# A change to a kernel

A Trainium2 kernel in Tile for eight cores. Each change is traced through the code before it is run; then its result is given, and at the end why.

## The inputs

From the reference program:

~~~python
D_MODEL = 1024
BATCH = 1
SEQ = 256
DEPTH = 1
DEC_BATCH = 1
DEC_SEQ = 2048
PAST_LEN = 128
D_MIX = D_MODEL
HEAD_DIM = 64
N_Q_HEADS = (D_MIX // 2) // HEAD_DIM
N_KV_HEADS = 2
Q_PER_KV = N_Q_HEADS // N_KV_HEADS
D_ATTN = N_Q_HEADS * HEAD_DIM
D_KV = N_KV_HEADS * HEAD_DIM
D_LRU = D_MIX - D_ATTN
N_LRU_BLOCKS = 8
LRU_BLOCK = D_LRU // N_LRU_BLOCKS
LRU_C = 8.0
CONV_W = 4
CONV_PAD = (2, 1)
D_IN = D_ATTN + 2 * D_KV + 2 * D_LRU
D_FF = 4 * D_MODEL
GRID_W = 64
ROPE_HALF = HEAD_DIM // 2
ROPE_THETA = 10000.0
Q_BLOCK = 128
EPS = 1e-6
kernel_name = "hymba_rglru_axial_gqa_encoder"
_drawn_inputs = setup_float32
def setup_float32(seed: int = 0) -> dict:
    key = jax.random.key(0)
    ks = jax.random.split(key, 20)
    f32 = jnp.float32
    def nrm(k, shape, scale):
        return jax.random.normal(k, shape, f32) * scale
    a0 = jax.random.uniform(ks[12], (DEPTH, 2, D_LRU), f32, minval=0.9, maxval=0.999)
    return {
        "x_prompt": nrm(ks[0], (BATCH, SEQ, D_MODEL), 1.0),
        "x_sample": nrm(ks[1], (DEC_BATCH, DEC_SEQ, D_MODEL), 1.0),
        "norm_mix_g": 1.0 + nrm(ks[2], (DEPTH, D_MODEL), 0.02),
        "w_in": nrm(ks[3], (DEPTH, D_MODEL, D_IN), D_MODEL ** -0.5),
        "q_norm_g": 1.0 + nrm(ks[4], (DEPTH, HEAD_DIM), 0.02),
        "k_norm_g": 1.0 + nrm(ks[5], (DEPTH, HEAD_DIM), 0.02),
        "conv_w": nrm(ks[6], (DEPTH, CONV_W, D_LRU), CONV_W ** -0.5),
        "conv_b": nrm(ks[7], (DEPTH, D_LRU), 0.01),
        "lru_wa": nrm(ks[8], (DEPTH, 2, N_LRU_BLOCKS, LRU_BLOCK, LRU_BLOCK), LRU_BLOCK ** -0.5),
        "lru_ba": nrm(ks[9], (DEPTH, 2, D_LRU), 0.01),
        "lru_wx": nrm(ks[10], (DEPTH, 2, N_LRU_BLOCKS, LRU_BLOCK, LRU_BLOCK), LRU_BLOCK ** -0.5),
        "lru_bx": nrm(ks[11], (DEPTH, 2, D_LRU), 0.01),
        "lru_lambda": jnp.log(a0) - jnp.log1p(-a0),
        "w_out": nrm(ks[13], (DEPTH, D_MIX, D_MODEL), D_MIX ** -0.5),
        "norm_mlp_g": 1.0 + nrm(ks[14], (DEPTH, D_MODEL), 0.02),
        "w_up": nrm(ks[15], (DEPTH, D_MODEL, D_FF), D_MODEL ** -0.5),
        "w_down": nrm(ks[16], (DEPTH, D_FF, D_MODEL), D_FF ** -0.5),
        "norm_final_g": 1.0 + nrm(ks[17], (D_MODEL,), 0.02),
    }
def setup_float32(seed=0):
    import zlib
    import numpy as np
    out = dict(_drawn_inputs(seed))
    spreads = {}
    factors = {'norm_mix_g': 4.647,
     'q_norm_g': 8.0,
     'k_norm_g': 8.0,
     'lru_ba': 36.691,
     'lru_bx': 33.948,
     'norm_mlp_g': 10.885,
     'norm_final_g': 8.213,
     'conv_b': 6.241}
    for name, (base, spread) in spreads.items():
        noise = np.random.default_rng([zlib.crc32(name.encode()), seed]).standard_normal(out[name].shape)
        drawn = base * np.exp(spread * noise) if base else spread * noise
        out[name] = __import__('jax').numpy.asarray(drawn.astype(out[name].dtype))
    for name, factor in factors.items():
        out[name] = (out[name] * factor).astype(out[name].dtype)
    return out
def setup_inputs():
    return {k: jnp.asarray(v).astype(jnp.bfloat16) for k, v in setup_float32(0).items()}
~~~

## The kernel

This version passes the check below. Parts that the changes do not touch are left out, as marked.

~~~python
import numpy as np
import ml_dtypes
import concourse.bass as bass
import concourse.tile as tile
from concourse import mybir
BF = mybir.dt.bfloat16
F32 = mybir.dt.float32
ALU = mybir.AluOpType
AF = mybir.ActivationFunctionType
X = mybir.AxisListType.X
ALL8 = ("core_a", "core_b", "hbm")
GROUPS = [list(range(8))]
EPS = 1e-6
GC0 = 0.7978845608028654
GC1 = 0.044715
def input_shard_spec():
    return {
# ... lines 18 to 20 left out
        "conv_b": (None, ALL8),
# ... lines 22 to 27 left out
def _rope_tables():
    inv = (10000.0 ** (-np.arange(0, 32, 2, dtype=np.float32) / 32)).astype(np.float32)
    cos = np.zeros((8, 128, 3, 64), np.float32)
    sin = np.zeros((8, 128, 3, 64), np.float32)
    for core in range(8):
        for a in range(3):
            t = np.arange(128)
            pos = core * 256 + a * 128 + t if a < 2 else core * 32 + t % 32
            ar = (pos // 64).astype(np.float32)[:, None] * inv
            ac = (pos % 64).astype(np.float32)[:, None] * inv
            cos[core, :, a] = np.concatenate([np.cos(ar), np.cos(ar), np.cos(ac), np.cos(ac)], 1)
            sin[core, :, a] = np.concatenate([-np.sin(ar), np.sin(ar), -np.sin(ac), np.sin(ac)], 1)
    return np.concatenate([cos.reshape(8, 128, 192), sin.reshape(8, 128, 192)], 2)
def kernel(tc, ins, outs):
    nc = tc.nc
    bf = ml_dtypes.bfloat16
    rope_d = nc.inline_tensor(_rope_tables(), name="rope_tab")
    eye_d = nc.inline_tensor(np.eye(128, dtype=np.float32).astype(bf), name="eye_tab")
    msk = np.zeros((128, 2, 128), np.float32)
# ... lines 47 to 55 stand in the diff
    w_dn = ins["w_down"][0]
    xs_d = ins["x_sample"][0]
    xp_d = ins["x_prompt"][0]
    MP = tc.sbuf_pool(name="mem", bufs=1)
    M = MP.__enter__()
    p_sp = tc.psum_pool(name="p_sp", bufs=3, reuse_waits="tile")
    PSP = p_sp.__enter__()
    p_mm = tc.psum_pool(name="p_mm", bufs=1, reuse_waits="tile")
    PMM = p_mm.__enter__()
    def sp_t(dt=F32, n=1024):
        return PSP.tile([128, n], dt, name="sp", tag="sp")
    def mm_t(dt=F32, n=512):
        return PMM.tile([128, n], dt, name="mm", tag="mm")
    def acc_t():
        return PMM.tile([128, 512], F32, name="acc", tag="acc")
    K = 1024
    class Region:
        def __init__(self, lo, hi):
            self.lo, self.hi, self.cur = lo, hi, lo
        def __call__(self, name, shape, dt):
            nb = int(np.prod(shape[1:])) * (2 if dt == BF else 4)
            nb = (nb + 31) // 32 * 32
            o = self.cur
            self.cur += nb
            assert self.cur <= self.hi, (name, self.cur, self.hi)
            return M.tile(shape, dt, name=name, offset=o)
    W1 = Region(0, 64 * K)
    W2 = Region(64 * K, 80 * K)
    W3 = Region(80 * K, 144 * K)
    R = Region(144 * K, 207 * K)
    TOP = R
# ... lines 87 to 93 stand in the diff
    ones = R("ones", [128, 128], BF)
    xq = R("xq", [128, 256], BF)
    catA = [R("catA%d" % a, [128, 4, 128], BF) for a in range(2)]
    catP = R("catP", [128, 4, 32], BF)
    catR = R("catR", [128, 4, 288], BF)
    mpad = R("mpad", [128, 128], BF)
    x1a = R("x1a", [128, 1024], F32)
# ... lines 101 to 112 left out
    kvg = R("kvg", [128, 8, 548], BF)
    vpg = R("vpg", [128, 2, 130], BF)
    qT = [R("qT%d" % a, [128, 4, 128], BF) for a in range(2)]
    qTp = R("qTp", [128, 128], BF)
    pts = [R("pt%d" % i, [128, 2, 2, 256], BF) for i in range(2)]
    augs = [R("aug%d" % i, [128, 2, 128], BF) for i in range(2)]
    orow = [R("orow%d" % i, [128, 2, 2, 64], BF) for i in range(2)]
    mxs = [R("mx%d" % i, [128, 32], F32) for i in range(2)]
    late1 = R.cur
    win_q = W1("win_q", [128, 8, 512], BF)
    win_y = W1("win_y", [128, 8, 512], BF)
    win_kv = W1("win_kv", [128, 8, 256], BF)
    win_xb = [W1("win_xb%d" % i, [128, 4, 512], BF) for i in range(2)]
    xpr = W1("xpr", [128, 1024], BF)
    rope = W1("rope", [128, 2, 3, 64], F32)
    cosg = W1("cosg", [128, 2, 2, 3, 64], F32)
    gqk = W1("gqk", [128, 2, 64], BF)
# ... lines 130 to 136 stand in the diff
    junk = W1("junk", [128, 1024], BF)
    diag = W1("diag", [128, 3, 128], F32)
    onesf = W1("onesf", [128, 128], F32)
    qtmp = [[W2("qt%d%d" % (i, j), [128, 512], F32) for j in range(4)] for i in range(2)]
    ktmp = [W3("kt%d" % j, [128, 384], F32) for j in range(4)]
    krow = W3("krow", [128, 3, 128], BF)
    xbs = W3("xbs", [128, 4, 288], BF)
    gy = W3("gy", [128, 4, 288], BF)
    recr = W3("recr", [128, 4, 288], BF)
    xpd = W3("xpd", [128, 2308], BF)
    xcb = W3("xcb", [128, 2304], BF)
    thr = W3("thr", [128, 2304], F32)
    thi = W3("thi", [128, 2304], F32)
    ev = W3("ev", [128, 2304], F32)
    hbt = W3("hbt", [128, 2304], BF)
    hs = W3("hs", [64, 2304], BF)
    vec = W3("vec", [128, 8], BF)
    vecf = W3("vecf", [128, 8], F32)
    sp_ = W3("sp_", [128, 16], F32)
    wraw = W3("wraw", [128, 2, 64], BF)
    wab = W3("wab", [128, 128], BF)
    wxb = W3("wxb", [128, 128], BF)
# ... lines 159 to 189 stand in the diff
    nc.vector.memset(kvs[:, 288:548], 1.0)
    nc.vector.memset(vps[:], 1.0)
    nc.vector.memset(mpad[:], 0.0)
# ... lines 193 to 264 stand in the diff
    nc.vector.tensor_copy(kvs[:, 0:288], tk[:, 0:288])
    with tc.collective(replica_groups=GROUPS, shared_outs=[kvg[:], vpg[:]], sems=1, stream="kv") as cc:
        (r,) = cc.sems
# ... lines 268 to 294 stand in the diff
        nc.vector.tensor_copy(wxb[sl, sl], wraw[sl, 1, :])
# ... lines 296 to 372 stand in the diff
        mp3 = mpad[:].rearrange("p (g c) -> p g c", g=2)[:, :, 0:2]
# ... lines 374 to 380 stand in the diff
        for k2 in range(2):
            for g in range(2):
                sl = slice(64 * g, 64 * g + 64)
                nc.tensor.matmul(sp[:, 512 * g + 256 * k2:512 * g + 256 * k2 + 256], kvg[sl, kk, 128 * k2:128 * k2 + 128], qT[a][sl, 2 * cp:2 * cp + 2, :], start=True, stop=False)
            for g in range(2):
                sl = slice(64 * g, 64 * g + 64)
                nc.tensor.matmul(sp[:, 512 * g + 256 * k2:512 * g + 256 * k2 + 256], ones[sl, :], augs[u % 2][sl], start=False, stop=True)
        pt = pts[kk % 2]
        nc.scalar.activation(pt[:].rearrange("p g k f -> p (g k f)"), sp[:], AF.Exp)
        return pt
    def pv(u, kk, pt, acc):
        for k2 in range(2):
            for g in range(2):
                for c in range(2):
# ... lines 395 to 498 stand in the diff
        t = M.tile([128, 2, 1024], BF, name="wdn%d" % f, offset=80 * K + 4 * K * f)
        nc.sync.dma_start(out=t[:], in_=wdn_r[:, 2 * f:2 * f + 2, :])
        wdn.append(t)
    RL = Region(late0, 207 * K)
    aTB = RL("aTB", [128, 32, 128], BF)
    x1b = RL("x1b", [128, 1024], F32)
    h2b = RL("h2b", [128, 1024], BF)
# ... lines 506 to 509 left out
    nf = ins["norm_final_g"]
    nf = nf[:] if not isinstance(nf, bass.AP) else nf
    nc.sync.dma_start(out=gfl[:], in_=nf.partition_broadcast(128))
    for j in range(4):
        nc.sync.dma_start(out=gfq[32 * j:32 * j + 32, :], in_=nf[256 * j:256 * j + 256].partition_broadcast(32))
    def rnorm(xt, nfree, g, out, col, combine, jk_):
        s = small[:, col:col + 1]
        nc.scalar.activation(jk_, xt, AF.Square, accum_out=s)
        if combine:
            p = mm_t()
            nc.tensor.matmul(p[:, 0:1], cmod[:], s, start=True, stop=True)
            s = p[:, 0:1]
        nc.vector.tensor_scalar(small[:, col + 1:col + 2], s, 1.0 / 1024, EPS, op0=ALU.mult, op1=ALU.add)
        nc.gpsimd.tensor_tensor(small[:, col + 1:col + 2], small[:, col + 1:col + 2], mhalf[:, 0:1], op=ALU.pow)
        nc.vector.scalar_tensor_tensor(out, xt, small[:, col + 1:col + 2], g, op0=ALU.mult, op1=ALU.mult)
    x1 = [x1a, x1b]
    h2 = [h2a, h2b]
    def wo(k, h0, n):
        return (woutA if k < 4 else woutL)[:, k % 4, h0:h0 + n]
    def w_out_sample(a):
        p = sp_t()
        for k in (0, 1, 2, 3, 4, 5, 6, 7):
            lh = catA[a][:, k, :] if k < 4 else catR[:, k - 4, 128 * a:128 * a + 128]
            for h in range(2):
                nc.tensor.matmul(p[:, 512 * h:512 * h + 512], lh, wo(k, 512 * h, 512), start=(k == 0), stop=(k == 7))
        nc.vector.tensor_tensor(x1[a][:], p[:], xs[a][:], op=ALU.add)
        rnorm(x1[a][:], 1024, gml[:], h2[a][:], 48 + 2 * a, False, h2[a][:])
        t = mm_t(BF, 1024)
        for k in range(8):
            nc.tensor.transpose(t[:, 128 * k:128 * k + 128], h2[a][:, 128 * k:128 * k + 128], ident[:])
        dst = (h2TA if a == 0 else h2TB)[:, :, 0:128]
        nc.vector.tensor_copy(dst, t[:].rearrange("p (k q) -> p k q", k=8))
# ... lines 542 to 591 left out
    with tc.collective(replica_groups=GROUPS, shared_outs=[yqg[:]], sems=1, stream="kv") as cc:
        (r,) = cc.sems
        i = cc.remote_dma_broadcast_einops(yqg[:], yq[:], remote_sem=r, repeat="R p f -> S p R f")
        cc.wait_inc(r, i, acquire=[yqg[:]])
    for j in range(4):
        nc.sync.dma_start(out=outs[0][0].rearrange("(R t) d -> t R d", t=32)[:, :, 256 * j:256 * j + 256], in_=yqg[32 * j:32 * j + 32, :, :])
    for a in range(2):
        with tc.collective(replica_groups=GROUPS, shared_outs=[yg[a][:]], sems=1, stream="kv") as cc:
            (r,) = cc.sems
            i = cc.remote_dma_broadcast_einops(yg[a][:], h2[a][:], remote_sem=r, repeat="R p f -> S p R f")
            cc.wait_inc(r, i, acquire=[yg[a][:]])
# ... lines 603 to 606 left out
~~~

## The check

Each version is built for the chip and then run in the instruction-level simulator with its race detector on. The run must end, and the outputs must be finite and agree with the reference within bounds. A version can fail by a data race, a semaphore race, a deadlock, NaN or inf, wrong values, a read of memory that it has not written, or a refusal by the build. The simulator fills memory that was never written with NaN and refuses most reads of bytes that still belong to an earlier tile. Tile gives a tile its slot at its first write; tiles of one tag take their slots in the order in which the code first writes them, while other ready work may be reordered; a deadlock over slots is found when the kernel is built.

## Change 1, to the kernel above

~~~diff
--- before.py
+++ after.py
@@ -47,9 +47,8 @@
     for g in range(2):
         for c in range(2):
             msk[64 * g + c, c, :] = 1.0
-    msk_d = nc.inline_tensor(msk.reshape(128, 256).astype(bf), name="msk_tab")
     cm = (np.arange(128)[:, None] % 32 == np.arange(128)[None, :] % 32).astype(np.float32)
-    cm_d = nc.inline_tensor(cm, name="cm_tab")
+    msk_d = nc.inline_tensor(np.concatenate([msk.reshape(128, 256), cm], 1).astype(bf), name="msk_tab")
     w_in = ins["w_in"][0]
     w_out = ins["w_out"][0]
     w_up = ins["w_up"][0]
@@ -87,7 +86,8 @@
     xs = [R("xs%d" % a, [128, 1024], BF) for a in range(2)]
     ident = R("ident", [128, 128], BF)
     cmod = R("cmod", [128, 128], F32)
-    maskb = R("maskb", [128, 2, 128], BF)
+    misc = R("misc", [128, 384], BF)
+    maskb = misc[:, 0:256].rearrange("p (c q) -> p c q", c=2)
     small = R("small", [128, 64], F32)
     st = R("st", [128, 32], F32)
     mhalf = R("mhalf", [128, 32], F32)
@@ -130,7 +130,7 @@
     gqf = W1("gqf", [128, 2, 64], F32)
     gmix = W1("gmix", [128, 8], BF)
     gmixf = W1("gmixf", [128, 8], F32)
-    hT = W1("hT", [128, 8, 384], BF)
+    hT = [W1("hT%d" % a, [128, 8, n], BF) for a, n in enumerate((128, 128, 32))]
     yf = W1("yf", [128, 4, 288], F32)
     yu = W1("yu", [128, 4, 288], F32)
     rbc = W1("rbc", [128, 288], F32)
@@ -159,31 +159,31 @@
     dcw = W3("dcw", [128, 2, 64], BF)
     esum = W3("esum", [128, 2, 64], BF)
     win_r = w_in.rearrange("(k p) n -> p k n", p=128)
+    DVE, ACT, POOL, PE = mybir.EngineType.DVE, mybir.EngineType.Activation, mybir.EngineType.Pool, mybir.EngineType.PE
+    gate = mybir.DependencyInfo(mybir.DependencyClass.Sync, mybir.DependencyReason.DATA)
+    def gated(d, on):
+        tc.add_manual_dep(d.ins, on.ins.name, gate, reason="keep the exchanges' DMA rings free")
+    ms_ = tc.manual_schedule(engines={DVE, ACT, POOL, PE})
+    ms_.__enter__()
+    nc.sync.dma_start(out=xs[0][:], in_=xs_d[0:128])
     nc.scalar.dma_start(out=ident[:], in_=eye_d[:, :])
-    nc.sync.dma_start(out=xs[0][:], in_=xs_d[0:128])
+    nc.sync.dma_start(out=xs[1][:], in_=xs_d[128:256])
     nc.scalar.dma_start(out=gmix[:], in_=ins["norm_mix_g"][0].rearrange("(k p) -> p k", p=128))
-    nc.sync.dma_start(out=xs[1][:], in_=xs_d[128:256])
-    for j in range(4):
-        nc.scalar.dma_start(out=xpr[32 * j:32 * j + 32, :], in_=xp_d)
     nc.sync.dma_start(out=win_kv[:], in_=win_r[:, :, 512:768])
-    nc.scalar.dma_start(out=rope[:].rearrange("p a b c -> p (a b c)"), in_=rope_d[bass.ds(nc.scalar.partition_id(), 1), :, :].rearrange("o p f -> (o p) f"))
-    nc.gpsimd.dma_start(out=gqk[:, 1, :], in_=ins["k_norm_g"][0].partition_broadcast(128))
+    nc.scalar.dma_start(out=xpr[0:32, :], in_=xp_d)
+    nc.scalar.dma_start(out=gqk[:, 1, :], in_=ins["k_norm_g"][0].partition_broadcast(128))
+    nc.gpsimd.dma_start(out=rope[:].rearrange("p a b c -> p (a b c)"), in_=rope_d[bass.ds(nc.gpsimd.partition_id(), 1), :, :].rearrange("o p f -> (o p) f"))
     nc.gpsimd.dma_start(out=gqk[:, 0, :], in_=ins["q_norm_g"][0].partition_broadcast(128))
-    for i in range(2):
-        nc.sync.dma_start(out=win_xb[i][:], in_=win_r[:, 4 * i:4 * i + 4, 768:1280])
-    nc.sync.dma_start(out=win_q[:], in_=win_r[:, :, 0:512])
-    nc.sync.dma_start(out=win_y[:], in_=win_r[:, :, 1280:1792])
     for j, nm in ((2, "lru_lambda"), (0, "lru_ba"), (1, "lru_bx")):
         nc.gpsimd.dma_start(out=vec[:, j:j + 1], in_=ins[nm][0].flatten().rearrange("(c o) -> c o", o=1))
-    for d in range(2):
-        nc.gpsimd.dma_start(out=vec[64 * d:64 * d + 64, 3:4], in_=ins["conv_b"][0].rearrange("(c o) -> c o", o=1))
+    nc.gpsimd.dma_start(out=vec[0:64, 3:4], in_=ins["conv_b"][0].rearrange("(c o) -> c o", o=1))
     nc.gpsimd.dma_start(out=vec[:, 4:6], in_=ins["conv_w"][0].flatten().rearrange("(w x) -> x w", x=128))
     nc.gpsimd.dma_start(out=wraw[:, 0, :], in_=ins["lru_wa"][0].rearrange("d o c e -> (d o c) e"))
     nc.gpsimd.dma_start(out=wraw[:, 1, :], in_=ins["lru_wx"][0].rearrange("d o c e -> (d o c) e"))
-    nc.gpsimd.dma_start(out=maskb[:].rearrange("p a b -> p (a b)"), in_=msk_d[:, :])
-    nc.gpsimd.dma_start(out=cmod[:], in_=cm_d[:, :])
+    nc.gpsimd.dma_start(out=misc[:], in_=msk_d[:, :])
     nc.vector.memset(mhalf[:], -0.5)
     nc.vector.memset(small[:], 0.0)
+    nc.vector.memset(st[:], 0.0)
     nc.scalar.activation(small[:, 63:64], mhalf[:, 0:1], AF.Exp)
     nc.vector.memset(onesf[:], 1.0)
     nc.vector.memset(ones[:], 1.0)
@@ -193,72 +193,113 @@
     nc.vector.memset(wab[:], 0.0)
     nc.vector.memset(wxb[:], 0.0)
     nc.vector.memset(esum[:], 0.0)
-    nc.vector.memset(xpd[0:64, 0:2], 0.0)
-    nc.vector.memset(xpd[0:64, 2050:2052], 0.0)
-    nc.vector.memset(xpd[64:128, 2306:2308], 0.0)
-    nc.vector.tensor_copy(gmixf[:], gmix[:])
+    nc.vector.memset(xpd[:, 0:2], 0.0)
+    nc.vector.memset(xpd[:, 2048:2052], 0.0)
+    nc.vector.memset(xpd[:, 2306:2308], 0.0)
+    nc.vector.memset(sp_[:, 7:8], 0.25)
+    TN = (128, 128, 32)
+    XS = (xs[0][:], xs[1][:], xpr[0:32, :])
+    evx = []
     for a in range(3):
-        src = xs[a][:] if a < 2 else xpr[:]
-        nc.scalar.activation(junk[:], src, AF.Square, accum_out=st[:, 16 + a:17 + a])
-    for k in range(8):
-        tp = mm_t(BF, 384) if k % 2 else sp_t(BF, 384)
-        for a in range(3):
-            src = xs[a] if a < 2 else xpr
-            nc.tensor.transpose(tp[:, 128 * a:128 * a + 128], src[:, 128 * k:128 * k + 128], ident[:])
-        if k % 2:
-            nc.scalar.activation(hT[:, k, :], tp[:], AF.Copy, scale=gmixf[:, k:k + 1])
-        else:
-            nc.vector.tensor_scalar(hT[:, k, :], tp[:], gmixf[:, k:k + 1], None, op0=ALU.mult)
+        n = TN[a]
+        tp = (sp_t if a else mm_t)(BF, 1024)
+        for k in range(8):
+            nc.tensor.transpose(tp[:, n * k:n * k + n], XS[a][:, 128 * k:128 * k + 128], ident[0:n, 0:n])
+        nc.scalar.activation(junk[0:n, :], XS[a], AF.Square, accum_out=st[0:n, 16 + a:17 + a])
+        evx.append(nc.vector.tensor_tensor(hT[a][:], tp[:, 0:8 * n].rearrange("p (k q) -> p k q", k=8), gmix[:].unsqueeze(2).to_broadcast([128, 8, n]), op=ALU.mult))
+    gated(nc.sync.dma_start(out=win_q[:], in_=win_r[:, :, 0:512]), evx[0])
+    for i in range(2):
+        gated(nc.sync.dma_start(out=win_xb[i][:], in_=win_r[:, 4 * i:4 * i + 4, 768:1280]), evx[1])
+    for j in range(1, 4):
+        nc.vector.tensor_copy(st[32 * j:32 * j + 32, 18:19], st[0:32, 18:19])
     nc.vector.tensor_scalar(st[:, 0:3], st[:, 16:19], 1.0 / 1024, EPS, op0=ALU.mult, op1=ALU.add)
     nc.vector.tensor_scalar(st[:, 4:7], st[:, 0:3], EPS, None, op0=ALU.mult)
     nc.gpsimd.tensor_tensor(st[:, 12:15], st[:, 0:3], mhalf[:, 0:3], op=ALU.pow)
-    nc.gpsimd.tensor_copy(gqf[:], gqk[:])
-    nc.gpsimd.tensor_scalar(gqf[:, 0, :], gqf[:, 0, :], 0.125, None, op0=ALU.mult)
-    for qk in (1, 0):
-        nc.gpsimd.tensor_tensor(cosg[:, qk, 0], rope[:, 0], gqf[:, qk, :].unsqueeze(1).to_broadcast([128, 3, 64]), op=ALU.mult)
+    def rope_tab(eng, qk):
+        if qk == 0:
+            eng.tensor_scalar(gqf[:, 0, :], gqk[:, 0, :], 0.125, None, op0=ALU.mult)
+        else:
+            eng.tensor_copy(gqf[:, 1, :], gqk[:, 1, :])
+        eng.tensor_tensor(cosg[:, qk, 0], rope[:, 0], gqf[:, qk, :].unsqueeze(1).to_broadcast([128, 3, 64]), op=ALU.mult)
         gsw = gqf[:, qk, :].rearrange("p (h s e) -> p h s e", h=2, s=2)
         o = cosg[:, qk, 1].rearrange("p a (h s e) -> p a h s e", h=2, s=2)
         i_ = rope[:, 1].rearrange("p a (h s e) -> p a h s e", h=2, s=2)
         for s in range(2):
-            nc.gpsimd.tensor_tensor(o[:, :, :, s], i_[:, :, :, s], gsw[:, :, 1 - s].unsqueeze(1).to_broadcast([128, 3, 2, 16]), op=ALU.mult)
+            eng.tensor_tensor(o[:, :, :, s], i_[:, :, :, s], gsw[:, :, 1 - s].unsqueeze(1).to_broadcast([128, 3, 2, 16]), op=ALU.mult)
+    rope_tab(nc.vector, 1)
+    rope_tab(nc.gpsimd, 0)
     for a in range(3):
         nc.vector.tensor_scalar(diag[:, a, :], ident[:], st[:, 12 + a:13 + a], None, op0=ALU.mult)
-    bp = mm_t()
-    for a, (o, n) in enumerate(((0, 128), (128, 128), (256, 32))):
-        nc.tensor.matmul(bp[:, o:o + n], onesf[0:n, :], diag[0:n, a, 0:n], start=True, stop=True)
-    nc.vector.tensor_copy(rbc[:], bp[:, 0:288])
-    def rope_rows(src, A, H, ti, a0, tmp, sscol, dst):
-        raw, sq, t1, t2 = tmp
+    nc.scalar.activation(sp_[:, 0:1], vec[:, 2:3], AF.Abs)
+    nc.scalar.activation(sp_[:, 1:2], sp_[:, 0:1], AF.Exp, scale=-1.0)
+    nc.scalar.activation(sp_[:, 2:3], sp_[:, 1:2], AF.Ln, bias=1.0)
+    nc.scalar.activation(sp_[:, 15:16], sp_[:, 2:3], AF.Exp)
+    def rope_math(eng, src, A, H, ti, a0, t1, t2):
         f = A * H * 64
         v4 = lambda t: t[:, 0:f].rearrange("p (a h e) -> p a h e", a=A, h=H)
-        nc.scalar.activation(v4(raw) if A > 1 else raw[:, 0:f], src, AF.Copy)
-        nc.scalar.activation(v4(sq) if A > 1 else sq[:, 0:f], src, AF.Square)
-        AH = A * H
-        ss = small[:, sscol:sscol + AH]
-        nc.vector.tensor_reduce(ss, sq[:, 0:f].rearrange("p (h e) -> p h e", e=64), axis=X, op=ALU.add)
-        e3 = st[:, 4 + a0:4 + a0 + A].unsqueeze(2).to_broadcast([128, A, H])
-        nc.vector.scalar_tensor_tensor(ss.rearrange("p (a h) -> p a h", a=A), ss.rearrange("p (a h) -> p a h", a=A), 1.0 / 64, e3, op0=ALU.mult, op1=ALU.add)
-        nc.gpsimd.tensor_tensor(ss, ss, mhalf[:, 0:AH], op=ALU.pow)
         cs = cosg[:, ti, 0, a0:a0 + A].unsqueeze(2).to_broadcast([128, A, H, 64])
         sn = cosg[:, ti, 1, a0:a0 + A]
         for hh in range(2):
             for s in range(2):
                 b = 32 * hh + 16 * s
-                nc.gpsimd.tensor_tensor(v4(t2)[:, :, :, b:b + 16], v4(raw)[:, :, :, b + 16 - 32 * s:b + 32 - 32 * s],
-                                        sn[:, :, b:b + 16].unsqueeze(2).to_broadcast([128, A, H, 16]), op=ALU.mult)
-        nc.vector.tensor_tensor(v4(t1), v4(raw), cs, op=ALU.mult)
-        nc.vector.tensor_tensor(t1[:, 0:f], t1[:, 0:f], t2[:, 0:f], op=ALU.add)
+                eng.tensor_tensor(v4(t2)[:, :, :, b:b + 16], src[:, :, :, b + 16 - 32 * s:b + 32 - 32 * s],
+                                  sn[:, :, b:b + 16].unsqueeze(2).to_broadcast([128, A, H, 16]), op=ALU.mult)
+        eng.tensor_tensor(v4(t1), src, cs, op=ALU.mult)
+        eng.tensor_tensor(t1[:, 0:f], t1[:, 0:f], t2[:, 0:f], op=ALU.add)
+    def rope_dve(src, A, H, ti, a0, tmp, sscol, dst):
+        raw, sq, t1, t2 = tmp
+        AH = A * H
+        f = AH * 64
+        ss = small[:, sscol:sscol + AH]
+        nc.scalar.activation(sq[:, 0:f].rearrange("p (a h e) -> p a h e", a=A, h=H) if A > 1 else sq[:, 0:f], src if A > 1 else src.rearrange("p a h e -> p (a h e)"), AF.Square)
+        nc.vector.tensor_reduce(ss, sq[:, 0:f].rearrange("p (h e) -> p h e", e=64), axis=X, op=ALU.add)
+        e3 = st[:, 4 + a0:4 + a0 + A].unsqueeze(2).to_broadcast([128, A, H])
+        s3 = ss.rearrange("p (a h) -> p a h", a=A)
+        nc.vector.scalar_tensor_tensor(s3, s3, 1.0 / 64, e3, op0=ALU.mult, op1=ALU.add)
+        nc.gpsimd.tensor_tensor(ss, ss, mhalf[:, 0:AH], op=ALU.pow)
+        rope_math(nc.vector, src, A, H, ti, a0, t1, t2)
         nc.vector.tensor_tensor(dst, t1[:, 0:f].rearrange("p (h e) -> p h e", e=64), ss.unsqueeze(2).to_broadcast([128, AH, 64]), op=ALU.mult)
+    def rope_pool(src, H, a0, tmp, sscol, dst):
+        raw, sq, t1, t2 = tmp
+        f = H * 64
+        ss = small[:, sscol:sscol + H]
+        nc.scalar.activation(raw[:, 0:f], src, AF.Copy)
+        for h in range(H):
+            nc.scalar.activation(sq[:, 64 * h:64 * h + 64], src[:, 64 * h:64 * h + 64], AF.Square, accum_out=small[:, sscol + h:sscol + h + 1])
+        nc.gpsimd.tensor_scalar(ss, ss, 1.0 / 64, st[:, 4 + a0:5 + a0], op0=ALU.mult, op1=ALU.add)
+        nc.gpsimd.tensor_tensor(ss, ss, mhalf[:, 0:H], op=ALU.pow)
+        rope_math(nc.gpsimd, raw[:, 0:f].rearrange("p (a h e) -> p a h e", a=1, h=H), 1, H, 0, a0, t1, t2)
+        nc.gpsimd.tensor_tensor(dst, t1[:, 0:f].rearrange("p (h e) -> p h e", e=64), ss.unsqueeze(2).to_broadcast([128, H, 64]), op=ALU.mult)
     pkv = sp_t()
-    for a in range(3):
+    for a in range(2):
         for k in range(8):
-            nc.tensor.matmul(pkv[:, 256 * a:256 * a + 256], hT[:, k, 128 * a:128 * a + 128], win_kv[:, k, :], start=(k == 0), stop=(k == 7))
+            nc.tensor.matmul(pkv[:, 256 * a:256 * a + 256], hT[a][:, k, :], win_kv[:, k, :], start=(k == 0), stop=(k == 7))
+    for k in range(8):
+        for j in range(4):
+            nc.tensor.matmul(pkv[32 * j:32 * j + 32, 512:768], hT[2][:, k, :], win_kv[:, k, :], start=(k == 0), stop=(k == 7))
     pk3 = pkv[:, 0:768].rearrange("p (a f) -> p a f", f=256)
+    rope_dve(pk3[:, :, 0:128].rearrange("p a (h e) -> p a h e", h=2), 3, 2, 1, 0, ktmp, 0, krow[:].rearrange("p a (h e) -> p (a h) e", e=64))
     nc.vector.tensor_tensor(kvs[:, 288:548].rearrange("p (a g e) -> p a g e", a=2, g=2)[:, :, :, 0:64],
                             pk3[:, 0:2, 128:256].rearrange("p a (g e) -> p a g e", g=2),
                             st[:, 12:14].unsqueeze(2).unsqueeze(3).to_broadcast([128, 2, 2, 64]), op=ALU.mult)
     nc.vector.tensor_scalar(vps[:].rearrange("p (g e) -> p g e", g=2)[:, :, 0:64], pk3[:, 2, 128:256].rearrange("p (g e) -> p g e", g=2), st[:, 14:15], None, op0=ALU.mult)
-    rope_rows(pk3[:, :, 0:128].rearrange("p a (h e) -> p a h e", h=2), 3, 2, 1, 0, ktmp, 0, krow[:].rearrange("p a (h e) -> p (a h) e", e=64))
+    wq = win_q[:].rearrange("p k (g c d) -> p k c g d", g=2, c=4)
+    qrows = [W3("qrow%d" % a, [128, 512], BF) for a in range(3)]
+    def q_mm(p, a, k):
+        nc.tensor.matmul(p[:], hT[a][:, k, :], wq[:, k], start=(k == 0), stop=(k == 7))
+    def q_transpose(a):
+        H = 8 if a < 2 else 2
+        tq = mm_t(BF, 512)
+        for c in range(H // 2):
+            nc.tensor.transpose(tq[:, 128 * c:128 * c + 128], qrows[a][:, 128 * c:128 * c + 128], ident[:])
+        if a < 2:
+            nc.vector.tensor_copy(qT[a][:].rearrange("p c t -> p (c t)"), tq[:])
+        else:
+            nc.vector.tensor_copy(qTp[:], tq[:, 0:128])
+    q3 = lambda t, H: t.rearrange("p (h e) -> p h e", e=64)
+    pq0 = sp_t(F32, 512)
+    for k in range(6):
+        q_mm(pq0, 0, k)
     tk = mm_t(BF, 384)
     for a, n in ((0, 128), (1, 128), (2, 32)):
         nc.tensor.transpose(tk[:, 128 * a:128 * a + n], krow[0:n, a, :], ident[0:n, 0:n])
@@ -268,27 +309,38 @@
         i = cc.remote_dma_broadcast_einops(kvg[:], kvs[:], remote_sem=r, repeat="R p f -> S p R f")
         i += cc.remote_dma_broadcast_einops(vpg[:], vps[0:32], remote_sem=r, repeat="R (p q) f -> S (R p) q f", sizes={"q": 2})
         cc.wait_inc(r, i, acquire=[kvg[:], vpg[:]])
+    for k in range(6, 8):
+        q_mm(pq0, 0, k)
+    bp = mm_t()
+    for a, (o, n) in enumerate(((0, 128), (128, 128), (256, 32))):
+        nc.tensor.matmul(bp[:, o:o + n], onesf[0:n, :], diag[0:n, a, 0:n], start=True, stop=True)
+    nc.scalar.activation(rbc[:], bp[:, 0:288], AF.Copy)
+    rope_dve(pq0[:].rearrange("p (a h e) -> p a h e", a=1, h=8), 1, 8, 0, 0, qtmp[0], 8, q3(qrows[0][:], 8))
+    def ch_mm(p, w, q):
+        for a, o in enumerate((0, 128, 256)):
+            for k in range(8):
+                nc.tensor.matmul(p[:, o:o + TN[a]], w(k)[:, q:512:4], hT[a][:, k, :], start=(k == 0), stop=(k == 7))
     for q in range(4):
         p = sp_t(F32, 512) if q % 2 else mm_t()
-        for k in range(8):
-            nc.tensor.matmul(p[:, 0:288], win_xb[k // 4][:, k % 4, q:512:4], hT[:, k, 0:288], start=(k == 0), stop=(k == 7))
+        ch_mm(p, lambda k: win_xb[k // 4][:, k % 4, :], q)
         nc.vector.tensor_tensor(xbs[:, q, :], p[:, 0:288], rbc[:], op=ALU.mult)
-    with tc.collective(replica_groups=GROUPS, shared_outs=[xpd[0:64, :]], sems=1, stream="lru") as cc:
+    with tc.collective(replica_groups=GROUPS, shared_outs=[xpd[:]], sems=1, stream="lru") as cc:
         (r,) = cc.sems
-        i = cc.remote_dma_broadcast_einops(xpd[0:64, 2:2050], xbs[:, :, 0:256], remote_sem=r, rearrange="R (S p) q f -> S (p q) (R f)")
-        i += cc.remote_dma_broadcast_einops(xpd[0:64, 2052:2308], xbs[:, :, 256:288], remote_sem=r, rearrange="R (S p) q f -> S (p q) (R f)")
-        cc.wait_inc(r, i, acquire=[xpd[0:64, :]])
-    nc.vector.tensor_copy(xpd[64:128, 0:2307], xpd[0:64, 1:2308])
+        i = 0
+        for h in range(2):
+            sl = slice(64 * h, 64 * h + 64)
+            i += cc.remote_dma_broadcast_einops(xpd[sl, 2 - h:2050 - h], xbs[:, :, 0:256], remote_sem=r, rearrange="R (S p) q f -> S (p q) (R f)")
+            i += cc.remote_dma_broadcast_einops(xpd[sl, 2052 - h:2308 - h], xbs[:, :, 256:288], remote_sem=r, rearrange="R (S p) q f -> S (p q) (R f)")
+        cc.wait_inc(r, i, acquire=[xpd[:]])
+    q_transpose(0)
     nc.gpsimd.tensor_copy(vecf[:, 0:6], vec[:, 0:6])
-    nc.scalar.activation(sp_[:, 0:1], vecf[:, 2:3], AF.Abs)
-    nc.scalar.activation(sp_[:, 1:2], sp_[:, 0:1], AF.Exp, scale=-1.0)
-    nc.scalar.activation(sp_[:, 2:3], sp_[:, 1:2], AF.Ln, bias=1.0)
+    nc.gpsimd.tensor_copy(cmod[:], misc[:, 256:384])
+    nc.vector.tensor_copy(vecf[64:128, 3:4], vec[0:64, 3:4])
     nc.vector.tensor_scalar(sp_[:, 3:4], vecf[:, 2:3], -1.0, 0.0, op0=ALU.mult, op1=ALU.max)
     nc.vector.tensor_tensor(sp_[:, 4:5], sp_[:, 2:3], sp_[:, 3:4], op=ALU.add)
     nc.vector.tensor_scalar(sp_[:, 5:6], sp_[:, 4:5], -4.0, None, op0=ALU.mult)
     nc.vector.tensor_scalar(sp_[:, 6:7], sp_[:, 4:5], -8.0, None, op0=ALU.mult)
     nc.vector.tensor_scalar(sp_[:, 8:10], vecf[:, 0:2], 0.5, None, op0=ALU.mult)
-    nc.vector.memset(sp_[:, 7:8], 0.25)
     for h in range(2):
         sl = slice(64 * h, 64 * h + 64)
         nc.vector.tensor_copy(wab[sl, sl], wraw[sl, 0, :])
@@ -296,77 +348,79 @@
         nc.vector.tensor_copy(esum[sl, h, :], ident[sl, sl])
         for w2 in range(2):
             nc.vector.tensor_scalar(dcw[sl, w2, :], ident[sl, sl], vecf[sl, 4 + w2:5 + w2], None, op0=ALU.mult)
-    wq = win_q[:].rearrange("p k (g c d) -> p k c g d", g=2, c=4)
-    qrows = [W3("qrow%d" % a, [128, 512], BF) for a in range(3)]
-    for a in range(3):
-        p = sp_t(F32, 512)
-        for k in range(8):
-            if a < 2:
-                nc.tensor.matmul(p[:], hT[:, k, 128 * a:128 * a + 128], wq[:, k], start=(k == 0), stop=(k == 7))
-            else:
-                for j in range(4):
-                    nc.tensor.matmul(p[32 * j:32 * j + 32, 0:128], hT[:, k, 256:288], wq[:, k, j], start=(k == 0), stop=(k == 7))
-        H = 8 if a < 2 else 2
-        rope_rows(p[:, 0:64 * H], 1, H, 0, a, qtmp[a % 2], 8 + 8 * a, qrows[a][:, 0:64 * H].rearrange("p (h e) -> p h e", e=64))
-        tq = mm_t(BF, 512)
-        for c in range(H // 2):
-            nc.tensor.transpose(tq[:, 128 * c:128 * c + 128], qrows[a][:, 128 * c:128 * c + 128], ident[:])
-        if a < 2:
-            nc.vector.tensor_copy(qT[a][:].rearrange("p c t -> p (c t)"), tq[:])
-        else:
-            nc.vector.tensor_copy(qTp[:], tq[:, 0:128])
-    CH = [(0, 1024), (1024, 1024), (2048, 256)]
+    CH = [(0, 512), (512, 512), (1024, 512), (1536, 512), (2048, 256)]
     def rev(t, base, L_, s0, n, off=0):
         hi = base + L_ - 1 - s0 + off
         lo = hi - n
         return t[:, hi:(lo if lo >= 0 else None):-1]
-    def subs(n):
-        return [(b, min(512, n - b)) for b in range(0, n, 512)]
-    def lru_front(ci):
+    lru_ev = []
+    def lru_conv(ci):
         o, n = CH[ci]
-        T_, s0, pb = (2048, o, 0) if ci < 2 else (256, 0, 2050)
-        p = sp_t()
-        for b, m in subs(n):
-            for w2 in range(2):
-                nc.tensor.matmul(p[0:64, b:b + m], dcw[:, w2, :], xpd[:, pb + s0 + b + 2 * w2:pb + s0 + b + 2 * w2 + m], start=(w2 == 0), stop=(w2 == 1))
-                nc.tensor.matmul(p[64:128, b:b + m], dcw[:, w2, :], rev(xpd, pb, T_, s0 + b, m, 2 * w2), start=(w2 == 0), stop=(w2 == 1))
-        nc.scalar.activation(xcb[:, o:o + n], p[:, 0:n], AF.Identity, bias=vecf[:, 3:4])
-        for gi, (wt, dst) in enumerate(((wab, thr), (wxb, thi))):
-            p = sp_t()
-            for b, m in subs(n):
-                nc.tensor.matmul(p[:, b:b + m], wt[:], xcb[:, o + b:o + b + m], start=True, stop=True)
-            nc.scalar.activation(dst[:, o:o + n], p[:, 0:n], AF.Tanh, bias=sp_[:, 8 + gi:9 + gi], scale=0.5)
+        T_, s0, pb = (2048, o, 0) if ci < 4 else (256, 0, 2050)
+        p = mm_t()
+        for w2 in range(2):
+            nc.tensor.matmul(p[0:64, 0:n], dcw[:, w2, :], xpd[:, pb + s0 + 2 * w2:pb + s0 + 2 * w2 + n], start=(w2 == 0), stop=(w2 == 1))
+            nc.tensor.matmul(p[64:128, 0:n], dcw[:, w2, :], rev(xpd, pb, T_, s0, n, 2 * w2), start=(w2 == 0), stop=(w2 == 1))
+        lru_ev.append(nc.scalar.activation(xcb[:, o:o + n], p[:, 0:n], AF.Identity, bias=vecf[:, 3:4]))
+    def lru_gate(ci, gi):
+        o, n = CH[ci]
+        wt, dst = ((wab, thr), (wxb, thi))[gi]
+        p = mm_t()
+        nc.tensor.matmul(p[:, 0:n], wt[:], xcb[:, o:o + n], start=True, stop=True)
+        nc.scalar.activation(dst[:, o:o + n], p[:, 0:n], AF.Tanh, bias=sp_[:, 8 + gi:9 + gi], scale=0.5)
+        if gi == 1:
+            nc.gpsimd.tensor_tensor(thi[:, o:o + n], thi[:, o:o + n], xcb[:, o:o + n], op=ALU.mult)
+            nc.gpsimd.tensor_tensor(thi[:, o:o + n], thi[:, o:o + n], xcb[:, o:o + n], op=ALU.add)
+    def lru_exp(ci):
+        o, n = CH[ci]
         nc.scalar.activation(ev[:, o:o + n], thr[:, o:o + n], AF.Exp, bias=sp_[:, 6:7], scale=sp_[:, 6:7])
         nc.scalar.activation(thr[:, o:o + n], thr[:, o:o + n], AF.Exp, bias=sp_[:, 5:6], scale=sp_[:, 5:6])
-        nc.gpsimd.tensor_scalar(thi[:, o:o + n], thi[:, o:o + n], 1.0, None, op0=ALU.add)
-        nc.gpsimd.tensor_tensor(thi[:, o:o + n], thi[:, o:o + n], xcb[:, o:o + n], op=ALU.mult)
-    def lru_back():
+    def lru_sqrt():
         nc.scalar.activation(ev[:], ev[:], AF.Sqrt, bias=sp_[:, 7:8], scale=-0.25)
         for o, n in CH:
             nc.gpsimd.tensor_tensor(ev[:, o:o + n], ev[:, o:o + n], thi[:, o:o + n], op=ALU.mult)
+    def lru_scan():
         for o, n in ((0, 2048), (2048, 256)):
             nc.vector.tensor_tensor_scan(out=hbt[:, o:o + n], data0=thr[:, o:o + n], data1=ev[:, o:o + n], initial=0.0, op0=ALU.mult, op1=ALU.add)
-        for ci, (o, n) in enumerate(CH):
-            base, T_, s0 = (0, 2048, o) if ci < 2 else (2048, 256, 0)
-            p = sp_t()
-            for b, m in subs(n):
-                nc.tensor.matmul(p[0:64, b:b + m], esum[:, 0, :], hbt[:, o + b:o + b + m], start=True, stop=False)
-                nc.tensor.matmul(p[0:64, b:b + m], esum[:, 1, :], rev(hbt, base, T_, s0 + b, m), start=False, stop=True)
-            nc.scalar.activation(hs[:, o:o + n], p[0:64, 0:n], AF.Copy)
-    for ci in range(3):
-        lru_front(ci)
+    def lru_sum(ci):
+        o, n = CH[ci]
+        base, T_, s0 = (0, 2048, o) if ci < 4 else (2048, 256, 0)
+        p = mm_t()
+        nc.tensor.matmul(p[0:64, 0:n], esum[:, 0, :], hbt[:, o:o + n], start=True, stop=False)
+        nc.tensor.matmul(p[0:64, 0:n], esum[:, 1, :], rev(hbt, base, T_, s0, n), start=False, stop=True)
+        nc.scalar.activation(hs[:, o:o + n], p[0:64, 0:n], AF.Copy, scale=0.5)
+    def lru_return():
+        with tc.collective(replica_groups=GROUPS, shared_outs=[recr[:]], sems=1, stream="lru") as cc:
+            (r,) = cc.sems
+            i = cc.remote_dma_broadcast_einops(recr[:, :, 0:256], hs[:, 0:2048], remote_sem=r, rearrange="R (p q) (S f) -> S (R p) q f", sizes={"q": 4, "S": 8})
+            i += cc.remote_dma_broadcast_einops(recr[:, :, 256:288], hs[:, 2048:2304], remote_sem=r, rearrange="R (p q) (S f) -> S (R p) q f", sizes={"q": 4, "S": 8})
+            cc.wait_inc(r, i, acquire=[recr[:]])
+        nc.gpsimd.tensor_tensor(catR[:].rearrange("p q t -> p (q t)"), recr[:].rearrange("p q t -> p (q t)"), gy[:].rearrange("p q t -> p (q t)"), op=ALU.mult)
+    yf2, yu2 = (t[:].rearrange("p q t -> p (q t)") for t in (yf, yu))
+    def y_mm(q):
+        p = mm_t()
+        ch_mm(p, lambda k: win_y[:, k, :], q)
+        nc.vector.tensor_tensor(yf[:, q, :], p[:, 0:288], rbc[:], op=ALU.mult)
+    def y_poly():
+        nc.scalar.activation(yu2, yf2, AF.Square)
+        nc.gpsimd.tensor_scalar(yu2, yu2, GC0 * GC1, GC0, op0=ALU.mult, op1=ALU.add)
+        nc.gpsimd.tensor_tensor(yu2, yu2, yf2, op=ALU.mult)
+    def y_tanh():
+        nc.scalar.activation(yu2, yu2, AF.Tanh)
+        nc.vector.scalar_tensor_tensor(gy[:].rearrange("p q t -> p (q t)"), yu2, 1.0, yf2, op0=ALU.add, op1=ALU.mult)
     units = [(a, cp) for a in range(2) for cp in range(2)]
-    first_red = []
-    def smax_piece(u, idx):
+    def smax_piece(i):
+        u, idx = i // 8, i % 8
+        if u > 3:
+            return
         a, cp = units[u]
         c, kq = idx // 4, idx % 4
         p = sp_t()
         for g in range(2):
             sl = slice(64 * g, 64 * g + 64)
             nc.tensor.matmul(p[:, 512 * g:512 * g + 512], qT[a][sl, 2 * cp + c, :], kvg[sl, 2 * kq:2 * kq + 2, 0:256], start=True, stop=True)
-        ins_ = nc.vector.tensor_reduce(mxs[u % 2][:, 0:16].rearrange("p (g c k) -> p g c k", g=2, c=2)[:, :, c, kq:kq + 1].rearrange("p g o -> p (g o)"),
-                                       p[:].rearrange("p (g f) -> p g f", g=2), axis=X, op=ALU.max)
-        first_red.append(ins_)
+        nc.vector.tensor_reduce(mxs[u % 2][:, 0:16].rearrange("p (g c k) -> p g c k", g=2, c=2)[:, :, c, kq:kq + 1].rearrange("p g o -> p (g o)"),
+                                p[:].rearrange("p (g f) -> p g f", g=2), axis=X, op=ALU.max)
     def aug_make(u):
         mx = mxs[u % 2]
         nc.vector.tensor_reduce(mx[:, 16:20], mx[:, 0:16].rearrange("p (g k) -> p g k", k=4), axis=X, op=ALU.max)
@@ -374,7 +428,7 @@
         nc.vector.tensor_scalar(mp3, mx[:, 16:20].rearrange("p (g c) -> p g c", g=2), -1.0, None, op0=ALU.mult)
         tm = mm_t(BF, 128)
         nc.tensor.transpose(tm[:], mpad[:], ident[:])
-        nc.vector.tensor_tensor(augs[u % 2][:], tm[:].unsqueeze(1).to_broadcast([128, 2, 128]), maskb[:], op=ALU.mult)
+        nc.vector.tensor_tensor(augs[u % 2][:], tm[:].unsqueeze(1).to_broadcast([128, 2, 128]), maskb, op=ALU.mult)
     def st_exp(u, kk):
         a, cp = units[u]
         sp = sp_t()
@@ -395,104 +449,159 @@
                     i = 2 * g + c
                     nc.tensor.matmul(acc[:, 65 * i:65 * i + 65], pt[:, g, k2, 128 * c:128 * c + 128], kvg[:, kk, 288 + 130 * k2 + 65 * g:288 + 130 * k2 + 65 * g + 65],
                                      start=(kk == 0 and k2 == 0 and i == 0), stop=(kk == 7 and k2 == 1 and i == 3))
-    def finish_o(acc, n, rcol, ob):
-        v = acc[:, 0:65 * n].rearrange("p (i e) -> p i e", e=65)
-        rc = small[:, rcol:rcol + n]
-        nc.vector.reciprocal(rc.unsqueeze(2), v[:, :, 64:65])
-        nc.vector.tensor_tensor(ob, v[:, :, 0:64], rc.unsqueeze(2).to_broadcast([128, n, 64]), op=ALU.mult)
-    def unit_end(u, acc):
-        a, cp = units[u]
+    def unit_norm(u, acc):
         ob = orow[u % 2]
         v = acc[:, 0:260].rearrange("p (g c e) -> p g c e", g=2, c=2)
         rc = small[:, 32 + 4 * (u % 2):36 + 4 * (u % 2)].rearrange("p (g c) -> p g c", g=2)
         nc.vector.reciprocal(rc.unsqueeze(3), v[:, :, :, 64:65])
         for g in range(2):
             nc.vector.tensor_tensor(ob[:, :, g, :], v[:, g, :, 0:64], rc[:, g, :].unsqueeze(2).to_broadcast([128, 2, 64]), op=ALU.mult)
+    def unit_out(u):
+        a, cp = units[u]
+        ob = orow[u % 2]
         t = mm_t(BF, 256)
         for c in range(2):
             nc.tensor.transpose(t[:, 128 * c:128 * c + 128], ob[:, c].rearrange("p g e -> p (g e)"), ident[:])
         nc.vector.tensor_copy(catA[a][:, 2 * cp:2 * cp + 2, :], t[:].rearrange("p (c q) -> p c q", c=2))
-    def prompt_attn():
-        ob = W2b("orowp", [128, 2, 64], BF)
-        acc = acc_t()
+    W2b = Region(late1, 207 * K)
+    obp = W2b("orowp", [128, 2, 64], BF)
+    pns = [W2b("pn%d" % g, [128, 256], BF) for g in range(2)]
+    ptps = [W2b("ptp%d" % g, [128, 256], BF) for g in range(2)]
+    def pa_s(g):
+        sl = slice(64 * g, 64 * g + 64)
+        p = mm_t()
+        nc.tensor.matmul(p[:, 0:256], qTp[sl, :], kvg[sl, :, 256:288], start=True, stop=True)
+        mx = small[:, 44 + 2 * g:46 + 2 * g]
+        nc.vector.reduce_max(mx[:, 0:1], p[:, 0:256], axis=X)
+        nc.vector.tensor_scalar(mx[:, 1:2], mx[:, 0:1], -1.0, None, op0=ALU.mult)
+        nc.scalar.activation(pns[g][:], p[:, 0:256], AF.Exp, bias=mx[:, 1:2])
+    def pa_t(g):
+        t = mm_t(BF, 256)
+        for q in range(2):
+            nc.tensor.transpose(t[:, 128 * q:128 * q + 128], pns[g][:, q:256:2], ident[:])
+        nc.vector.tensor_copy(ptps[g][:], t[:])
+    def pa_v():
+        p = mm_t()
         for g in range(2):
-            sl = slice(64 * g, 64 * g + 64)
-            p = mm_t()
-            nc.tensor.matmul(p[:, 0:256], qTp[sl, :], kvg[sl, :, 256:288], start=True, stop=True)
-            mx = small[:, 44 + 2 * g:46 + 2 * g]
-            nc.vector.reduce_max(mx[:, 0:1], p[:, 0:256], axis=X)
-            nc.vector.tensor_scalar(mx[:, 1:2], mx[:, 0:1], -1.0, None, op0=ALU.mult)
-            pn = W2b("pn%d" % g, [128, 256], BF)
-            nc.scalar.activation(pn[:], p[:, 0:256], AF.Exp, bias=mx[:, 1:2])
-            t = mm_t(BF, 256)
             for q in range(2):
-                nc.tensor.transpose(t[:, 128 * q:128 * q + 128], pn[:, q:256:2], ident[:])
-            ptp = W2b("ptp%d" % g, [128, 256], BF)
-            nc.vector.tensor_copy(ptp[:], t[:])
-            for q in range(2):
-                nc.tensor.matmul(acc[:, 65 * g:65 * g + 65], ptp[:, 128 * q:128 * q + 128], vpg[:, q, 65 * g:65 * g + 65], start=(q == 0), stop=(q == 1))
-        finish_o(acc, 2, 40, ob[:])
+                nc.tensor.matmul(p[:, 65 * g:65 * g + 65], ptps[g][:, 128 * q:128 * q + 128], vpg[:, q, 65 * g:65 * g + 65], start=(q == 0), stop=(q == 1))
+        v = p[:, 0:130].rearrange("p (i e) -> p i e", e=65)
+        rc = small[:, 40:42]
+        nc.vector.reciprocal(rc.unsqueeze(2), v[:, :, 64:65])
+        nc.vector.tensor_tensor(obp[:], v[:, :, 0:64], rc.unsqueeze(2).to_broadcast([128, 2, 64]), op=ALU.mult)
+    def pa_o():
         t = mm_t(BF, 128)
-        nc.tensor.transpose(t[:], ob[:].rearrange("p g e -> p (g e)"), ident[:])
+        nc.tensor.transpose(t[:], obp[:].rearrange("p g e -> p (g e)"), ident[:])
         nc.vector.tensor_copy(catP[:], t[:].rearrange("p (c t) -> p c t", c=4))
-    W2b = Region(late1, 207 * K)
-    for i in range(8):
-        smax_piece(0, i)
-    for q in range(4):
-        p = mm_t()
-        for k in range(8):
-            nc.tensor.matmul(p[:, 0:288], win_y[:, k, q:512:4], hT[:, k, 0:288], start=(k == 0), stop=(k == 7))
-        nc.vector.tensor_tensor(yf[:, q, :], p[:, 0:288], rbc[:], op=ALU.mult)
-    yf2, yu2 = (t[:].rearrange("p q t -> p (q t)") for t in (yf, yu))
-    nc.gpsimd.tensor_tensor(yu2, yf2, yf2, op=ALU.mult)
-    nc.gpsimd.tensor_scalar(yu2, yu2, GC0 * GC1, GC0, op0=ALU.mult, op1=ALU.add)
-    nc.gpsimd.tensor_tensor(yu2, yu2, yf2, op=ALU.mult)
-    nc.scalar.activation(yu2, yu2, AF.Tanh)
-    nc.gpsimd.tensor_scalar(yu2, yu2, 0.5, 0.5, op0=ALU.mult, op1=ALU.add)
-    nc.gpsimd.tensor_tensor(gy[:].rearrange("p q t -> p (q t)"), yu2, yf2, op=ALU.mult)
-    for j in range(4):
-        nc.gpsimd.tensor_copy(xq[32 * j:32 * j + 32, :], xpr[32 * j:32 * j + 32, 256 * j:256 * j + 256])
-    lru_back()
-    with tc.collective(replica_groups=GROUPS, shared_outs=[recr[:]], sems=1, stream="lru") as cc:
-        (r,) = cc.sems
-        i = cc.remote_dma_broadcast_einops(recr[:, :, 0:256], hs[:, 0:2048], remote_sem=r, rearrange="R (p q) (S f) -> S (R p) q f", sizes={"q": 4, "S": 8})
-        i += cc.remote_dma_broadcast_einops(recr[:, :, 256:288], hs[:, 2048:2304], remote_sem=r, rearrange="R (p q) (S f) -> S (R p) q f", sizes={"q": 4, "S": 8})
-        cc.wait_inc(r, i, acquire=[recr[:]])
-    gate = mybir.DependencyInfo(mybir.DependencyClass.Sync, mybir.DependencyReason.DATA)
-    gi_ = first_red[0]
-    def gated(d):
-        tc.add_manual_dep(d.ins, gi_.ins.name, gate, reason="keep the exchanges' DMA rings free")
+    pq1 = acc_t()
+    m = 0
+    for k in range(0, 8, 2):
+        smax_piece(m)
+        m += 1
+        q_mm(pq1, 1, k)
+        q_mm(pq1, 1, k + 1)
+    rope_pool(pq1[:], 8, 1, qtmp[1], 16, q3(qrows[1][:], 8))
+    for ci in range(2):
+        smax_piece(m)
+        m += 1
+        lru_conv(ci)
+        smax_piece(m)
+        m += 1
+        lru_gate(ci, 0)
+        lru_gate(ci, 1)
+        lru_exp(ci)
+    aug_make(0)
+    for ci in range(2, 3):
+        smax_piece(m)
+        m += 1
+        lru_conv(ci)
+        smax_piece(m)
+        m += 1
+        lru_gate(ci, 0)
+        lru_gate(ci, 1)
+        lru_exp(ci)
+    gated(nc.sync.dma_start(out=win_y[:], in_=win_r[:, :, 1280:1792]), evx[2])
     nc.sync.dma_start(out=gml[:], in_=ins["norm_mlp_g"][0].partition_broadcast(128))
     for j in range(4):
         nc.sync.dma_start(out=gmq[32 * j:32 * j + 32, :], in_=ins["norm_mlp_g"][0][256 * j:256 * j + 256].partition_broadcast(32))
-    woutA = M.tile([128, 4, 1024], BF, name="woutA", offset=64 * K)
-    woutL = M.tile([128, 4, 1024], BF, name="woutL", offset=72 * K)
-    gated(nc.sync.dma_start(out=woutA[:].rearrange("(g d) c n -> g d c n", g=2)[0], in_=w_out[0:256].rearrange("(c d) n -> d c n", d=64)))
-    gated(nc.sync.dma_start(out=woutA[:].rearrange("(g d) c n -> g d c n", g=2)[1], in_=w_out[256:512].rearrange("(c d) n -> d c n", d=64)))
-    gated(nc.sync.dma_start(out=woutL[:], in_=w_out[512:1024].rearrange("(x q) n -> x q n", q=4)))
-    wup_r = w_up.rearrange("(k p) n -> p k n", p=128)
-    wup = []
-    for f in range(16):
-        t = M.tile([128, 8, 256], BF, name="wup%d" % f, offset=4 * K * f)
-        gated(nc.sync.dma_start(out=t[:], in_=wup_r[:, :, 256 * f:256 * f + 256]))
-        wup.append(t)
-    prev = None
+        nc.sync.dma_start(out=xq[32 * j:32 * j + 32, :], in_=xp_d[:, 256 * j:256 * j + 256])
+    def qp_():
+        p = mm_t()
+        for k in range(8):
+            for j in range(4):
+                nc.tensor.matmul(p[32 * j:32 * j + 32, 0:128], hT[2][:, k, :], wq[:, k, j], start=(k == 0), stop=(k == 7))
+        rope_pool(p[:, 0:128], 2, 2, qtmp[0], 24, q3(qrows[2][:, 0:128], 2))
+    F = {}
+    def put(u, kk, f, *a):
+        F.setdefault((u, kk), []).append((f, a))
+    put(0, 0, lru_conv, 3)
+    put(0, 1, lru_gate, 3, 0)
+    put(0, 1, lru_gate, 3, 1)
+    put(0, 2, lru_conv, 4)
+    put(0, 2, lru_exp, 3)
+    put(0, 3, lru_gate, 4, 0)
+    put(0, 3, lru_gate, 4, 1)
+    put(0, 4, lru_exp, 4)
+    put(0, 4, q_transpose, 1)
+    put(0, 5, qp_)
+    put(0, 6, y_mm, 0)
+    put(1, 2, y_mm, 1)
+    put(1, 3, q_transpose, 2)
+    put(1, 4, y_mm, 2)
+    put(1, 6, y_mm, 3)
+    put(1, 7, lru_sqrt)
+    put(2, 0, y_poly)
+    put(2, 2, pa_s, 0)
+    put(2, 3, pa_s, 1)
+    put(2, 4, pa_t, 0)
+    put(2, 4, pa_t, 1)
+    put(2, 5, pa_v)
+    put(2, 6, pa_o)
+    put(2, 4, y_tanh)
+    put(2, 6, lru_scan)
+    for ci in range(5):
+        put(3, 1 + ci, lru_sum, ci)
+    put(3, 5, lru_return)
+    def late_loads():
+        on = lru_ev[0]
+        woutA = M.tile([128, 4, 1024], BF, name="woutA", offset=64 * K)
+        woutL = M.tile([128, 4, 1024], BF, name="woutL", offset=72 * K)
+        gated(nc.sync.dma_start(out=woutA[:].rearrange("(g d) c n -> g d c n", g=2)[0], in_=w_out[0:256].rearrange("(c d) n -> d c n", d=64)), on)
+        gated(nc.sync.dma_start(out=woutA[:].rearrange("(g d) c n -> g d c n", g=2)[1], in_=w_out[256:512].rearrange("(c d) n -> d c n", d=64)), on)
+        gated(nc.sync.dma_start(out=woutL[:], in_=w_out[512:1024].rearrange("(x q) n -> x q n", q=4)), on)
+        wup_r = w_up.rearrange("(k p) n -> p k n", p=128)
+        wup = []
+        for f in range(16):
+            t = M.tile([128, 8, 256], BF, name="wup%d" % f, offset=4 * K * f)
+            gated(nc.sync.dma_start(out=t[:], in_=wup_r[:, :, 256 * f:256 * f + 256]), on)
+            wup.append(t)
+        return woutA, woutL, wup
+    pend = None
     for u in range(4):
-        aug_make(u)
-        acc = acc_t()
-        pend = None
+        acc_prev = acc if u else None
         for kk in range(8):
             pt = st_exp(u, kk)
-            if pend is not None:
+            if kk == 0 and u:
+                pv(u - 1, 7, pend, acc_prev)
+                unit_norm(u - 1, acc_prev)
+            elif kk > 0:
+                if kk == 1:
+                    if u:
+                        unit_out(u - 1)
+                    acc = acc_t()
                 pv(u, kk - 1, pend, acc)
             pend = pt
-            if u + 1 < 4:
-                smax_piece(u + 1, kk)
-        pv(u, 7, pend, acc)
-        unit_end(u, acc)
-        if u == 1:
-            prompt_attn()
-    nc.gpsimd.tensor_tensor(catR[:].rearrange("p q t -> p (q t)"), recr[:].rearrange("p q t -> p (q t)"), gy[:].rearrange("p q t -> p (q t)"), op=ALU.mult)
+            smax_piece(m)
+            m += 1
+            if kk == 7 and u < 3:
+                aug_make(u + 1)
+            for f, a_ in F.get((u, kk), ()):
+                f(*a_)
+    pv(3, 7, pend, acc)
+    unit_norm(3, acc)
+    unit_out(3)
+    ms_.__exit__(None, None, None)
+    woutA, woutL, wup = late_loads()
     wdn_r = w_dn.rearrange("(k p) n -> p k n", p=128)
     wdn = []
     for f in range(16):
~~~

### Trace

1. Hunks in order.
- Tables: `cm` joins `msk_d` as one [128, 384] BF table.
- SBUF: `misc` [128, 384] BF replaces `maskb`, which becomes a view of it. `hT` becomes three tiles with 128, 128 and 32 columns.
- Loads: everything from the first load through `unit_out(3)` is put under `manual_schedule` for DVE, ACT, POOL and PE, and the loads are reordered. `xpr` is loaded in rows 0:32 only, and `conv_b` goes into `vec[0:64, 3:4]` only. `st` is zeroed.
- Front: new `xpd` memsets, transposes per row block, split rope routines, early k/v, and four remote writes for `xpd`.
- Constants: `vecf`, `cmod` and `sp_` preparation, with a new copy into `vecf[64:128, 3:4]`.
- LRU: five chunks of at most 512 through `mm`, plus separate functions.
- Attention: score maxima run ten pieces ahead, `pv` and `unit_out` are delayed, and side work is placed by `put`. `late_loads` comes at the end.

2. Tables. 0 and 1 are exact in BF. `misc[:, 0:256]` viewed as (c q) has the old mask's shape. `cmod` is filled by `nc.gpsimd.tensor_copy(cmod[:], misc[:, 256:384])`, and its first printed reader is `rnorm`, much later. Region R grows by 256 bytes. Lines 101 to 112 are left out, so the total cannot be formed.

3. Does the 32-row `xpr` leave anything unwritten downstream? For a = 2, n = 32, the transposes use `ident[0:32, 0:32]` and write eight blocks of 32 columns. The multiply reads `tp[:, 0:256]`, exactly the written part. The square sum fills `st[0:32, 18:19]`, and three copies repeat it at rows 32, 64 and 96. `xq` now comes from `xp_d` by its own DMA, so no printed line still needs rows 32 to 127 of `xpr`.

4. Is PSUM accumulation sound in `pkv`? Rows a = 0 and 1 share bank 0 in sequence: the first group ends before the second group's `start`. The prompt part sits at fp32 column 512, the next bank, with one 32-partition quadrant for each j. The Trainium skill's PSUM page gives the cleared region as bank times written quadrants, so the four interleaved groups do not clear one another. The two halves of `lru_conv` likewise use different quadrants.

5. Rope operands. `rope_dve` gives DVE one PSUM tensor and one SBUF tensor. `rope_pool` first copies PSUM to `raw` on ACT, so Pool sees SBUF only. With s = 0 the slice is b+16 to b+32, and with s = 1 it is b−16 to b: the proper partner. The `small` columns that rope and attention use are 0..5, 8..15, 16..23, 24..25, 32..39, 40..41 and 44..47, with no overlap.

6. `xpd` halo. Lower rows hold data in columns 2..2049 and 2052..2307; upper rows in 1..2048 and 2051..2306. The memsets cover 0..1, 2048..2051 and 2306..2307. Upper columns 0, 2049, 2050 and 2307 therefore stay zero, which equals the old shifted copy, and the last tap ends at 2050+2+256 = 2308. Column 2048 of the upper half is set to zero and then filled by the exchange that declares `shared_outs=[xpd[:]]`.

7. `vec` and `vecf`. Who writes each byte that is read? The writers of `vec` are:
- columns 2, 0 and 1 on all 128 rows (`vec[:, j:j + 1]`);
- `nc.gpsimd.dma_start(out=vec[0:64, 3:4], ...)`, which is rows 0 to 63 of column 3;
- `vec[:, 4:6]`, all rows.

The old loop over d filled rows 64 to 127 of column 3 too; it is removed. The printed memset run, lines 188 to 199 with the diff, names `onesf`, `ones`, `kvs`, `vps`, `mpad`, `wab`, `wxb`, `esum`, `xpd` and `sp_`, but not `vec`. No line is missing between them.

8. The reader is `nc.gpsimd.tensor_copy(vecf[:, 0:6], vec[:, 0:6])`, on all 128 partitions and columns 0 to 5. It takes 64 elements at rows 64..127, column 3, that nothing has written. `vec` is a fresh W3 tile at its own offset, so those bytes hold the simulator's NaN. The later `nc.vector.tensor_copy(vecf[64:128, 3:4], vec[0:64, 3:4])` mends the destination before `lru_conv` uses the bias, so the arithmetic of the outputs would be right. The read itself still happens, and the check names a read of unwritten memory as a failure.

9. LRU scaling. `thi*xcb + xcb` equals the old (tanh+1)·xc. `hs` now takes `scale=0.5`, and `gy` drops its 0.5: the product is unchanged. `sp_[:, 15:16]` is written and not read.

10. Score maxima. Ten pieces precede the loop, so at unit u and kk the piece is 10+8u+kk. At u = 0, kk = 5 piece 15 completes unit 1, and `aug_make(1)` follows at kk = 7. Piece 16, at kk = 6, needs `qT[1]`, which `put(0, 4, q_transpose, 1)` has already written. Pieces 16 and 17 write `mxs[0]` after `aug_make(0)` has read it. Pieces from 32 on return at once.

11. Could the fixed order deadlock over slots? `mm` has one slot, and each tile's last reader is written before the next tile's first write, for example `tk` copied out before `bp`. `sp` holds three. `acc` is `pq1` first, read out by `rope_pool`, then each unit's tile, allocated at kk = 1 after `unit_norm` of the previous one. The `pts` parity also holds: at u = 1, kk = 0 slot 0 is written while `pv(0, 7)` reads slot 1. No cycle is seen. The gates name DVE and ACT instructions that do not depend on the gated loads.

12. Weighing. Deadlock, PSUM and value suspicions close on the printed lines. One fault remains, and it is met on every schedule: the Pool copy reads `vec[64:128, 3:4]`, which no DMA or memset fills. The forecast is a refused read of never-written memory, early in the run. The doubt is whether the simulator lets a plain copy carry the NaN, since the value is overwritten afterwards.

Verdict before the run: it reads memory that it has not written, or goes out of bounds (chance of passing: 17 in 100).

### Result

The version read memory that it had not written, or went out of bounds.

~~~text
concourse.bass_interp.WorkerFailure: Worker process crashed during simulation: 1 (exit code 1), 3 (exit code 1), 5 (exit code 1), 6 (exit code 1), 7 (exit code 1)
Worker 1 raised RuntimeError: Attempt to read data for sbuf tensor vec_188 (id: 89) accessed memory that's partially uninitialized
(The other workers' errors are in this exception's `raised`, and on stderr.)
~~~

## Trying a fix

Step 8 of the trace found this fault: the message's `vec_188` is `vec`, and its "partially uninitialized" bytes are rows 64 to 127 of column 3, read by the Pool copy into `vecf[:, 0:6]`. Filling them inside `vec` before that copy keeps the single `conv_b` load.

~~~diff
--- before.py
+++ after.py
@@ -334,7 +334,7 @@
         cc.wait_inc(r, i, acquire=[xpd[:]])
     q_transpose(0)
+    nc.vector.tensor_copy(vec[64:128, 3:4], vec[0:64, 3:4])
     nc.gpsimd.tensor_copy(vecf[:, 0:6], vec[:, 0:6])
     nc.gpsimd.tensor_copy(cmod[:], misc[:, 256:384])
-    nc.vector.tensor_copy(vecf[64:128, 3:4], vec[0:64, 3:4])
     nc.vector.tensor_scalar(sp_[:, 3:4], vecf[:, 2:3], -1.0, 0.0, op0=ALU.mult, op1=ALU.max)
     nc.vector.tensor_tensor(sp_[:, 4:5], sp_[:, 2:3], sp_[:, 3:4], op=ALU.add)
~~~

The DVE copy now writes the 64 missing elements before Pool reads columns 0 to 5, and Tile orders the two. `vecf` gets the same bias on both halves. The instruction count and the space are unchanged; Pool gains one wait on DVE, which waits only for loads and earlier work, so no cycle arises. The remaining risk is a later race or value fault in the large rewrite that the early stop hid. Chance of passing: 83 in 100.

The patched version passed the check.

The run confirms that filling rows 64 to 127 of `vec` first ends the refused read and that the outputs agree; the patched version was not run on a chip. It cures the fault and keeps the single `conv_b` load. The cost is order: Pool's copy into `vecf` now follows the DVE copy, and with it DVE's earlier work. By the code, restoring the second half of the `conv_b` load would also serve (not run).

## Why change 1 failed

A copy reads every element that its access pattern names, whether or not the result is used, so each must have a writer first. The rule comes from the check's text. Before the change, the loop over `d` loaded `conv_b` into both halves of the column, so every element of columns 0 to 5 had a writer before the Pool copy read them.

By the code, a chip would not be harmed by the failing version (not run): the stray values would reach only `vecf[64:128, 3:4]`, and `nc.vector.tensor_copy(vecf[64:128, 3:4], vec[0:64, 3:4])`, later in its code, overwrites them before `lru_conv` reads the bias. Tile orders two writes to the same bytes.

The trace in hindsight. Steps 7 and 8 decided it, and they hold.

Step 11 is false in "do not depend on the gated loads". `lru_ev[0]` comes from `lru_conv(0)`, which reads `xpd`, filled from `xbs`, computed with `win_xb`, a load gated on `evx[1]`. There is still no cycle: none of `evx` needs a gated load, and the loads gated on `lru_ev[0]` do not feed it.

The first result settles step 12's doubt whether a plain copy may carry unwritten data: the simulator refuses it. Step 2 left the region total open because of left-out lines. The patched version passed, so the check found no second fault behind the first.

To carry over. When a load is narrowed to part of a tile's rows, check every later reader of that column, including a copy or cast that takes in all rows of several columns, even if its result is overwritten before use.
